# A change to a kernel

A Trainium2 kernel in raw Bass. Each change is traced through the code before it is run; then its result is given, and at the end why.

## The inputs

From the reference program:

~~~python
D_MODEL = 2048
BATCH = 1
SEQ = 256
DEPTH = 2
MLSTM_HEADS = 4
MLSTM_V_DIM = D_MODEL // (2 * MLSTM_HEADS)
MLSTM_QK_DIM = MLSTM_V_DIM // 2
MLSTM_CHUNK = 64
CONV_WIDTH = 4
HEAD_DIM = 64
ATTN_HEADS = D_MODEL // (2 * HEAD_DIM)
KV_HEADS = 4
WINDOW = 128
ATTN_BLOCK = WINDOW
D_FF = 4 * D_MODEL
NORM_EPS = 1e-6
N_MOD = 6
MLSTM_QK_W = MLSTM_HEADS * MLSTM_QK_DIM
MLSTM_V_W = MLSTM_HEADS * MLSTM_V_DIM
ATTN_Q_W = ATTN_HEADS * HEAD_DIM
ATTN_KV_W = KV_HEADS * HEAD_DIM
D_MIX = MLSTM_V_W + ATTN_Q_W
IN_SIZES = (MLSTM_QK_W, MLSTM_QK_W, MLSTM_V_W, MLSTM_V_W, MLSTM_HEADS, MLSTM_HEADS, ATTN_Q_W, ATTN_KV_W, ATTN_KV_W)
D_IN = sum(IN_SIZES)
N_A_LAYERS = DEPTH // 2
N_B_LAYERS = DEPTH - N_A_LAYERS
S5_WIDTH = D_MODEL
S5_GROUP = 16
S5_GROUPS = S5_WIDTH // S5_GROUP
S5_STATE = 64
DT_MIN = 1e-3
DT_MAX = 1e-1
FOX_HEAD_DIM = 128
FOX_HEADS = D_MODEL // FOX_HEAD_DIM
FOX_WIDTH = FOX_HEADS * FOX_HEAD_DIM
Q_BLOCK = 128
RMS_EPS = 1e-6
NEG_INF = -1e30
def setup_inputs(seed=0):
    out = dict(first_inputs(seed))
    for name, value in second_inputs(seed + 1).items():
        if name != "x":
            out[name + "_2"] = value
    return out
def setup_inputs(seed=0):
    import zlib
    import numpy as np
    out = dict(_drawn_inputs(seed))
    spreads = {}
    factors = {'conv_b': 8.0,
     'b_i': 8.0,
     'g_mlstm_head': 3.274,
     'norm_post_2': 3.005,
     's5_a_re_2': 8.0,
     's5_b_glu_2': 8.0,
     'kv_norm_2': 4.75}
    for name, (base, spread) in spreads.items():
        noise = np.random.default_rng([zlib.crc32(name.encode()), seed]).standard_normal(out[name].shape)
        drawn = base * np.exp(spread * noise) if base else spread * noise
        out[name] = jnp.asarray(drawn.astype(out[name].dtype))
    for name, factor in factors.items():
        out[name] = (out[name] * factor).astype(out[name].dtype)
    return out
~~~

## The kernel

This version passes the check below. Parts that the changes do not touch are left out, as marked.

~~~python
import numpy as np
from contextlib import ExitStack
import concourse.bass as bass
from concourse import mybir
F32 = mybir.dt.float32
F32R = mybir.dt.float32r
ALU = mybir.AluOpType
ACT = mybir.ActivationFunctionType
AX = mybir.AxisListType
P = 128
T = 256
KT = 16
D = 2048
BIG = -1e30
RING = 5
EPS = 1e-6
PRE_MIX, POST_MIX, PRE_MLP, POST_MLP, B_ADA, CONV_W, CONV_B, G_HEAD, G_ATT, SINK, GATE_B = (
    0, 16, 32, 48, 64, 160, 192, 200, 208, 216, 232)
PER_LAYER = 234
S5_PRE, S5_POST, S5_D, S5_BGLU, KV_G, FOX_PRE, FOX_POST, C_COL, KV_BF = (
    2 * PER_LAYER + n for n in (0, 16, 32, 48, 64, 80, 96, 112, 128))
N_PRM = 2 * PER_LAYER + 129
IDENT, NDIST, MASKT, MASKF, N_CST = 0, 128, 512, 640, 1024
SHIFT_A, SCALE_A, GATE_A, SHIFT_M, SCALE_M, GATE_M = range(6)
SLABS = [("ka", 0), ("gate", 0), ("va", 0),
         ("qa", 0), ("q", 0), ("k", 0), ("qa", 1), ("v", 0), ("v", 1), ("qa", 2), ("q", 1), ("k", 1),
         ("qa", 3), ("ka", 1), ("va", 1), ("qa", 4), ("v", 2), ("v", 3), ("qa", 5), ("q", 2), ("k", 2),
         ("qa", 6), ("v", 4), ("v", 5), ("qa", 7), ("v", 6), ("q", 3), ("k", 3), ("v", 7)]
SLABS += [("os", v) for v in range(8)]
AT_SLAB = {s: n for n, s in enumerate(SLABS)}
V_ORDER = {s: c for c, s in enumerate(s for s in SLABS if s[0] in ("va", "v"))}
AT_S = [AT_SLAB["k", h] + 3 for h in range(4)]
AT_V = [max(AT_S[h], AT_SLAB["v", 2 * h + 1]) + 3 for h in range(4)]
AT_HIGH = [max(AT_SLAB["os", 2 * h + 1] + 2, AT_V[3] + 1) for h in range(4)]
AT_G = AT_SLAB["gate", 0]
N_IN, N_LAYER = 37, 37 + 16 + 128
J_IN = [0, N_LAYER]
J_OUT = [37, N_LAYER + 37]
J_MLP = [53, N_LAYER + 53]
J_U = 2 * N_LAYER
J_Z, J_GLU, J_Y2, J_KV = J_U + 16, J_U + 32, J_U + 48, J_U + 64
J_FOX = J_KV + 33
J_Y3 = J_FOX + 32
N_SLABS = J_Y3 + 16
def up_slab(l, j, n):
    return J_MLP[l] + 32 * j + n
def down_slab(l, j, n):
    return J_MLP[l] + 32 * j + 16 + n
# ... lines 49 to 54 stand in the diff
          31, 32, 33, 33, 35, 36] + list(range(37, 51)) + spread(J_MLP[0] + 3, J_MLP[0] + 110, 82)
         + [J_IN[1] + n for n in (3, 4, 10, 15, 16, 18, 19, 24, 25, 29, 30, 31, 32, 33)]
         + [J_MLP[1] + n for n in (4, 6, 8)] + spread(J_MLP[1] + 19, J_MLP[1] + 31, 13))
TILES_AFTER = {}
for _i, _j in enumerate(AFTER):
    TILES_AFTER.setdefault(_j, []).append(32 + _i)
TURNS = [J_OUT[0], down_slab(0, 3, 0), J_OUT[1], down_slab(1, 3, 0), J_Y2, J_Y3]
SIDE = 3
IN_DIRECT = [18, 21, 24, 27, 30]
DIRECT = (list(range(RAMP)) + IN_DIRECT + [s + 16 + r for s in TURNS[:-1] for r in range(SIDE)]
          + [J_FOX, J_FOX + 1])
SPLIT = {j: j + 1 for j in range(RAMP + 1, N_SLABS - 1) if j + 1 not in DIRECT and (j not in DIRECT or j in IN_DIRECT)}
SPLIT[J_FOX - 1], SPLIT[J_FOX] = J_FOX + 2, J_FOX + 3
del SPLIT[J_FOX + 2]
GROUPS = [slice(0, 1), slice(1, 2), slice(2, 4), slice(4, 8), slice(8, 12), slice(12, 16)]
POS, TILE_POS, OUT_POS, LOADS = {}, {}, [], []
def _slab_next(j):
    POS[j] = len(LOADS)
    LOADS.append(("slab", j))
def _tile_next(t):
    TILE_POS[t] = len(LOADS)
    LOADS.append(("tile", t))
for _k in range(16):
    _tile_next(_k)
    _tile_next(16 + _k)
for _j in range(RAMP, N_SLABS):
    _slab_next(_j)
    for _t in TILES_AFTER.get(_j, []):
        _tile_next(_t)
    if _j == J_GLU + 1:
        for _c in range(8):
            OUT_POS.append(len(LOADS))
            LOADS.append(("out", _c))
FREE_AT, _n = [], 0
for _kind, _j in LOADS:
    _n += _kind == "tile" or _kind == "slab" and _j not in DIRECT
    FREE_AT.append(_n)
BANK_OF = [j if j < RAMP else j % 3 for j in range(N_SLABS)]
HI_AT, _n = [], 0
for _j in range(N_SLABS):
    _n += _j not in DIRECT
    HI_AT.append(_n)
PLACE_OF = [-1 if j in DIRECT else HI_AT[j] % 2 for j in range(N_SLABS)]
def before(j, of):
    return max([i for i in range(max(0, j - 8), j) if of[i] == of[j]], default=-1)
class Tally:
    def __init__(self, sem):
        self.sem, self.n = sem, 0
    def up(self):
        self.n += 1
        return 1
def build(nc, d, out):
    ctx = ExitStack()
    with ctx:
        base = (nc.sbuf_base + 63) // 64 * 64
        top = nc.sbuf_usable_end
        kb = 1024
        def at(name, shape, off, dt=F32):
            return nc.alloc_sbuf_tensor_at(name, (P, *shape), dt, offset=off)
        def psum(name):
            return ctx.enter_context(nc.psum_tensor(name, [P, 512], F32))
# ... lines 116 to 123 left out
        PRM = at("prm", (N_PRM,), o); o += (4 * N_PRM + 63) // 64 * 64
        MOD = at("mod", (12, 16), o); o += 768
# ... lines 126 to 148 left out
        TACC = at("tacc", (3, T), A0)
        TS = [at(f"ts{i}", (3, T), A0 + 3 * kb * (i + 1)) for i in range(3)]
# ... lines 151 to 188 left out
        YT = [m(f"yt{i}", (T,), 90 + i) for i in range(2)]
# ... lines 190 to 215 left out
        NB = m("nb", (16,), 82)
# ... lines 217 to 237 left out
        s_free = sem("s_free")
# ... lines 239 to 241 left out
        s_cst, s_prm, s_x, s_out = sem("s_cst"), sem("s_prm"), sem("s_x"), sem("s_out")
# ... lines 243 to 247 left out
        s_xs, s_xsum, s_rx = sem("s_xs"), sem("s_xsum"), sem("s_rx")
# ... lines 249 to 272 left out
        s_pa5, s_pd5 = sem("s_pa5"), sem("s_pd5")
        s_att, s_atr, s_atk = sem("s_att"), sem("s_atr"), sem("s_atk")
        s_cz, s_cb, s_cp, s_cc = sem("s_cz"), sem("s_cb"), sem("s_cp"), sem("s_cc")
        s_bt, s_k0m, s_k0, s_kst = sem("s_bt"), sem("s_k0m"), sem("s_k0"), sem("s_kst")
        s_abl, s_aq, s_ab, s_abk = sem("s_abl"), sem("s_aq"), sem("s_ab"), sem("s_abk")
        s_pb = [sem(f"s_pb{i}") for i in range(3)]
        s_ks = sem("s_ks")
        s_xq, s_hx, s_h0 = sem("s_xq"), sem("s_hx"), sem("s_h0")
        s_x8, s_step = sem("s_x8"), sem("s_step")
        s_zt, s_yq, s_yu, s_gel = (sem(f"s_{n}") for n in ("zt", "yq", "yu", "gel"))
        s_zz, s_gt2, s_os, s_yt = sem("s_zz"), sem("s_gt2"), sem("s_os"), sem("s_yt")
        s_gg, s_gh, s_gl, s_nb = sem("s_gg"), sem("s_gh"), sem("s_gl"), sem("s_nb")
        s_fd, s_fa, s_kt, s_kd = sem("s_fd"), sem("s_fa"), sem("s_kt"), sem("s_kd")
        s_fs, s_fm, s_fx, s_fp, s_ft, s_fc, s_fv, s_fo = (
            sem(f"s_{n}") for n in ("fs", "fm", "fx", "fp", "ft", "fc", "fv", "fo"))
        s_fz, s_fg, s_fh, s_fl = (sem(f"s_{n}") for n in ("fz", "fg", "fh", "fl"))
        def bc(ap, n):
            return ap.rearrange("p (a t) -> p a t", a=1).to_broadcast([ap.shape[0], n, ap.shape[1]])
        def over_c(ap):
            return ap.rearrange("p (g c) -> p g c", c=1).to_broadcast([ap.shape[0], ap.shape[1], 16])
        def by_step(ap):
            return ap.rearrange("p (j s) -> p s j", j=4)
        def in_fours(ap):
            return ap.rearrange("p (s j) -> p s j", j=4)
        def tensor(e):
            release = {}
            def claim(b):
                if b in release:
                    e.wait_ge(release[b][0], release[b][1])
                return BK[b]
            def mm(o_, l_, r_, start, stop):
                return e.matmul(o_, l_, r_, start=start, stop=stop, skip_group_check=True)
            def tr(o_, i_):
                n = i_.shape[0]
                return e.transpose(o_, i_, ident[0:n, 0:n])
            def slab(j, x, first=None, order=range(KT)):
                e.wait_ge(s_hi, HI_AT[j])
                e.wait_ge(s_ev, max(1, before(j, BANK_OF) + 1))
                bank, w = BK[BANK_OF[j]], PLACE_OF[j]
                for q, k in enumerate(order):
                    if first:
                        first(k)
                    mm(bank[:, :], WH[w][:, k, :], x(k).rearrange("p a t -> p (a t)"), q == 0, False)
                e.wait_ge(s_free, FREE_AT[POS[j]])
                for q, k in enumerate(order):
                    last = mm(bank[:, 0:T], WL[w][:, k, :], x(k)[:, 0, :], False, q == KT - 1)
                last.then_inc(s_slab, 1)
            def hx(k):
                return HX[:, k, :, :]
            def h_chunk(i):
                def first(k):
                    if k % 4 == 0:
                        e.wait_ge(s_hh, 4 * (i + 1) + k // 4 + 1)
                        e.wait_ge(s_hl, 4 * (i + 1) + k // 4 + 1)
                return first
            def c_everywhere():
                e.wait_ge(s_one, 1)
                e.wait_ge(s_c, 16)
                for b in range(4):
                    mm(BK[4 + b][:, :], ONES[0:1, 0:128], CROW[0:1, 512 * b:512 * b + 512], True, True).then_inc(s_crow, 1)
# ... lines 333 to 343 stand in the diff
                last.then_inc(s_slab, RAMP)
                for r in range(3, RAMP):
                    release[r] = (s_ev, r + 1)
            def side(i):
                j0 = TURNS[i] + 16
                e.wait_ge(s_ev, j0)
                places = [POS[j0 + r] for r in range(SIDE)]
                for p_ in places:
                    e.wait_ge(s_raw[p_ % RING], 16 * (p_ // RING + 1))
                for q in GROUPS:
                    for r in range(SIDE):
                        for k in range(q.start, q.stop):
                            if r == 0:
                                e.wait_ge(s_xh, 16 * i + k + 1)
                            c0 = 0 if k < 8 else T
                            last = mm(BK[BANK_OF[j0 + r]][:, c0:c0 + T], RAW[places[r] % RING][:, k, :], SQ[:, k, :],
                                      k % 8 == 0, k % 8 == 7)
                        if q.stop == KT:
                            last.then_inc(s_slab, 1)
            def unsplit(j, h):
                e.wait_ge(s_ev, before(j, BANK_OF) + 1)
                e.wait_ge(s_raw[POS[j] % RING], 16 * (POS[j] // RING + 1))
                for k in range(KT):
                    c0 = 0 if k < 8 else T
                    last = mm(BK[BANK_OF[j]][:, c0:c0 + T], RAW[POS[j] % RING][:, k, :], h[:, k, :], k % 8 == 0,
                              k % 8 == 7)
                last.then_inc(s_slab, 1)
            def x_sum():
                bank = claim(3)
                for k in range(KT):
                    e.wait_ge(s_xs, k + 1)
                    last = mm(bank[:, 0:T], ONES[:, 0:128], HF[:, k, :], k == 0, k == KT - 1)
                last.then_inc(s_xsum, 1)
                release[3] = (s_rx, 1)
            def y_sums(i):
                ones = ONES[:, 0:128]
                yy = claim(3)[:, 0:T]
                e.wait_ge(s_yadd, 14 * (i + 1))
                mm(yy, ones, TACC[:, 0, :], True, False)
                if i < 5:
                    xy = claim(4)
                    mm(xy[:, :], ones, TACC[:, 1:3, :].rearrange("p a t -> p (a t)"), True, False)
                e.wait_ge(s_ysq, 16 * i + 16)
                mm(yy, ones, TS[15 % 3][:, 0, :], False, True).then_inc(s_ysum, 1)
                release[3] = (s_ry, i + 1)
                if i < 5:
                    e.wait_ge(s_y2, 16 * i + 16)
                    e.wait_ge(s_t1, 16 * i + 16)
                    mm(xy[:, :], ones, TS[15 % 3][:, 1:3, :].rearrange("p a t -> p (a t)"), False, True).then_inc(s_xsum, 1)
                    release[4] = (s_sx, i + 1)
            def v_turned(l, i, src):
                kind, n = SLABS[i]
                bank = claim(5)
                e.wait_ge(s_ev, J_IN[l] + i + 1)
                tr(bank[:, 0:128], src[:, 0:128])
                tr(bank[:, 128:256], src[:, 128:256]).then_inc(s_vt, 1)
                c = 10 * l + V_ORDER[kind, n]
                release[5] = (s_vd, c + 1)
            def gates(l):
                bank = claim(5)
# ... lines 404 to 407 left out
            def scores(l, i):
# ... lines 409 to 411 left out
                halves = [(claim(3 + par), slice(64 * par, 64 * par + 64)) for par in range(2)]
# ... lines 413 to 426 left out
            def values(l, i):
# ... lines 428 to 432 left out
                for blk in range(2):
                    for par in range(2):
                        v = slice((2 * pair + par) * 64, (2 * pair + par) * 64 + 64)
                        a = slice(64 * par, 64 * par + 64)
# ... lines 437 to 461 left out
            def m_values(l, h):
# ... lines 463 to 466 left out
                for i in range(2):
                    v = slice(256 * h + 128 * i, 256 * h + 128 * i + 128)
# ... lines 469 to 507 left out
            def first_out(l, mixed):
# ... lines 509 to 512 left out
                for part in (list(range(8, 16)) + list(range(4)), range(4, 8)):
# ... lines 514 to 516 left out
                    e.wait_ge(s_free, FREE_AT[POS[j]])
# ... lines 518 to 566 left out
            def s5_tables(m):
# ... lines 568 to 575 left out
                for n in range(3):
                    for g in range(4):
                        if m == 40 + 16 * n + 3 * g:
# ... lines 579 to 582 left out
                            for i in range(4):
                                for ri in range(2):
                                    for w in range(4):
                                        rows = slice(32 * w, 32 * w + 32)
# ... lines 587 to 590 left out
            def s5_inputs(q):
# ... lines 592 to 597 left out
                for ri in range(2):
                    for i in range(4):
                        for w in range(4):
                            rows = slice(32 * w, 32 * w + 32)
# ... lines 602 to 606 left out
            def s5_outputs(q):
# ... lines 608 to 612 left out
                for n in range(3):
                    for w in range(4):
                        rows = slice(32 * w, 32 * w + 32)
# ... lines 616 to 618 left out
                for j in range(4):
                    for ri in range(2):
                        for w in range(4):
                            rows = slice(32 * w, 32 * w + 32)
# ... lines 623 to 628 left out
            def third():
# ... lines 630 to 634 left out
                for n in range(16):
                    slab(J_Z + n, hx)
# ... lines 637 to 643 left out
                for n in range(16):
                    slab(J_GLU + n, hx, None if n else passed)
# ... lines 646 to 676 left out
            def f_values(h):
                bank, tf, v = claim(7), PF[h % 3], slice(128 * h, 128 * h + 128)
# ... lines 679 to 716 left out
        def scalar(e):
# ... lines 718 to 730 left out
            def half(j, dst, rows=slice(0, P), scale=1.0):
# ... lines 732 to 739 left out
            def x_rms_first():
# ... lines 741 to 745 left out
                rsqrt(RS[:, :], BK[3][:, 0:T], D, LN0[:, :], s_rx)
            def to_h_first(c, shift):
                q = slice(4 * c, 4 * c + 4)
# ... lines 749 to 759 left out
            def y_parts(i, n, gg):
                y, ts = YT[n % 2][:, :], TS[n % 3] if n else TACC
# ... lines 762 to 767 left out
                act(ts[:, 0, :], y, ACT.Square).then_inc(s_ysq, 1)
                if i < 5:
                    act(ts[:, 2, :], y, ACT.Square, scale=gg[:, n:n + 1]).then_inc(s_y2, 1)
# ... lines 771 to 779 left out
            def to_h(i, scale, shift=None):
                e.wait_ge(s_ry, i + 1)
                e.wait_ge(s_sx, i + 1)
                rsqrt(RS[:, :], SX[:, :], D, LN[i][:, :], s_rx)
                def chunk(c):
                    q = slice(4 * c, 4 * c + 4)
# ... lines 786 to 800 left out
            def mixer_half(l, n):
                kind, i = SLABS[n]
                j = J_IN[l] + n
                if kind == "gate":
                    half(j, GT[0:36, :], slice(0, 36))
# ... lines 806 to 843 left out
            def att_exp(l, i):
# ... lines 845 to 848 left out
                for par in range(2):
# ... lines 850 to 852 left out
                    for blk, s in ((0, slice(0, 256)), (1, slice(256, 384))):
                        n = 2 * par + blk
                        act(t_[:, s], t_[:, s], ACT.Exp, scale=0.125, bias=nm[:, n:n + 1], accum_out=rs[:, n:n + 1])
                    last = act(es[:, 2 * par:2 * par + 2], nm[:, 2 * par:2 * par + 2], ACT.Exp,
                               bias=PRM[:, at_:at_ + 1])
                last.then_inc(s_ex, 1)
            def att_probs(l, i):
# ... lines 860 to 863 left out
                for par in range(2):
                    t_ = TA[i % 2][par]
                    for n, q in ((0, slice(0, 256)), (1, slice(256, 384))):
# ... lines 867 to 887 left out
            def att_high(l):
                for g in range(2):
                    e.wait_ge(s_qn, 2 * l + g + 1)
                    for k in range(4 * g, 4 * g + 4):
                        c = PER_LAYER * l + G_ATT + k
                        last = act(QA[:, k, :], QA[:, k, :], ACT.Copy, scale=PRM[:, c:c + 1])
                    last.then_inc(s_ag, 1)
                    e.wait_ge(s_ag, 2 * l + g + 1)
                    q = slice(4 * g, 4 * g + 4)
# ... lines 897 to 927 left out
            def m_high(l, h):
                q = slice(2 * h, 2 * h + 2)
# ... lines 930 to 992 left out
            def s5_parameters(m):
# ... lines 994 to 1009 left out
                for n in range(4):
# ... lines 1011 to 1017 left out
                    if m in (b, b + 1):
                        rows, c = slice(64 * (m - b), 64 * (m - b) + 64), slice(16 * (m - b), 16 * (m - b) + 16)
# ... lines 1020 to 1125 left out
            def z_tanh(n):
                if n:
                    e.wait_ge(s_zz, n)
                e.wait_ge(s_ev, J_Z + n + 1)
                act(ZT[:, :], Z[:, n, :], ACT.Tanh, scale=0.5).then_inc(s_zt, 1)
            def glu_half(n):
                if n >= 2:
                    e.wait_ge(s_gl, 17 + n - 2)
                half(J_GLU + n, ZF[n % 2][:, :])
            def glu_tanh(n):
                e.wait_ge(s_nb, 1)
                e.wait_ge(s_ev, J_GLU + n + 1)
                act(ZF[n % 2][:, :], ZF[n % 2][:, :], ACT.Tanh, scale=0.5, bias=NB[:, n:n + 1]).then_inc(s_gt2, 1)
# ... lines 1139 to 1141 left out
            def third():
                to_h(3, PRM[:, S5_PRE:S5_PRE + 16])
# ... lines 1144 to 1150 left out
                for n in range(17):
# ... lines 1152 to 1155 left out
                    if n:
                        half(J_Z + n - 1, Z[:, n - 1, :])
                    next_high(J_Z + n)
# ... lines 1159 to 1171 left out
                for n in range(16):
                    if n:
                        glu_half(n - 1)
                    if n:
                        next_high(J_GLU + n)
# ... lines 1177 to 1180 left out
                for n in range(16):
# ... lines 1182 to 1189 left out
                    if n:
                        y_parts(4, n - 1, PRM[:, S5_POST:S5_POST + 16])
                y_half(4, 15, 0.25)
                y_parts(4, 15, PRM[:, S5_POST:S5_POST + 16])
                y_rms(4)
            def kv_half(n):
                if n == 0:
                    half(J_KV, CN[0:16, :], slice(0, 16))
# ... lines 1198 to 1213 left out
            def f_exp(h):
# ... lines 1215 to 1219 left out
                for c, q in ((0, slice(0, 256)), (1, slice(256, 384))):
# ... lines 1221 to 1233 left out
            def fourth():
                to_h(4, PRM[:, KV_G:KV_G + 16])
# ... lines 1236 to 1243 left out
                for c in range(4):
                    q = slice(4 * c, 4 * c + 4)
# ... lines 1246 to 1256 left out
                for n in range(16):
# ... lines 1258 to 1265 left out
                    if n:
                        y_parts(5, n - 1, PRM[:, FOX_POST:FOX_POST + 16])
                y_half(5, 15, 0.5)
                y_parts(5, 15, PRM[:, FOX_POST:FOX_POST + 16])
# ... lines 1270 to 1277 left out
            e.wait_ge(s_prm, 16)
# ... lines 1279 to 1288 left out
        def vector(e):
            own, own4 = Tally(s_v), Tally(s_x8)
            def settled(ins):
                ins.then_inc(s_v, own.up())
                e.wait_ge(s_v, own.n)
            def tt(o_, a_, b_, op):
                return e.tensor_tensor(o_, a_, b_, op)
            def ts(o_, a_, s1, s2, op0, op1=None):
                if op1 is None:
                    return e.tensor_scalar(o_, a_, s1, None, op0)
                return e.tensor_scalar(o_, a_, s1, s2, op0, op1)
# ... lines 1300 to 1308 left out
            def low(j):
# ... lines 1310 to 1313 left out
                tt(WL[w][:, :, :], RAW[POS[j] % RING][:, :, :], WH[w][:, :, :].bitcast(F32),
                   ALU.subtract).then_inc(s_free, 1)
            def next_low(j):
                for t in TILES_AFTER.get(j, []):
                    tile(t)
                if j in SPLIT:
                    low(SPLIT[j])
            def tile(t):
                p, k = divmod(t, 16)
                l, piece = PIECES[p]
                place = TILE_POS[t]
                raw = RAW[place % RING][:, :, :].rearrange("p a b -> p (a b)")
                e.wait_ge(s_raw[place % RING], 16 * (place // RING + 1))
                stt(raw, raw, 0.5, CB[:, :], ALU.mult, ALU.mult, MOD[:, 6 * l + piece, k:k + 1]).then_inc(s_free, 1)
                if p > 1 and k == 15:
                    e.wait_ge(s_free, FREE_AT[place])
                    ended(p, slice(0, 16)).then_inc(s_mod, 1)
            def ended(p, q):
                l, piece = PIECES[p]
                col_ = MOD[:, 6 * l + piece, q]
                b0 = PER_LAYER * l + B_ADA + 16 * piece
                last = tt(col_, col_, PRM[:, b0 + q.start:b0 + q.stop], ALU.add)
                if piece in (SCALE_A, SCALE_M):
                    settled(last)
                    g = PER_LAYER * l + (PRE_MIX if piece == SCALE_A else PRE_MLP)
                    last = stt(col_, col_, 1.0, PRM[:, g + q.start:g + q.stop], ALU.add, ALU.mult)
                if piece in (GATE_A, GATE_M):
                    settled(last)
                    g = PER_LAYER * l + (POST_MIX if piece == GATE_A else POST_MLP)
                    last = tt(col_, col_, PRM[:, g + q.start:g + q.stop], ALU.mult)
                return last
# ... lines 1345 to 1347 left out
            def scaled(k, gs, first=False):
                stt((HF if first else SQ)[:, k, :], X[:, k, :], gs[:, k:k + 1], RS[:, :], ALU.mult,
                    ALU.mult).then_inc(s_hs, 1)
            def h_chunk_low(i, c):
                q = slice(4 * c, 4 * c + 4)
# ... lines 1353 to 1366 left out
            def gate(i):
                if i < 4:
                    return modulation(i // 2, GATE_M if i % 2 else GATE_A)
                return PRM[:, S5_POST:S5_POST + 16]
            def y_add(i, n):
                q = slice(0, 1 if i == 5 else 3)
# ... lines 1373 to 1380 left out
            def y_slab(i, n):
# ... lines 1382 to 1385 left out
                next_low(TURNS[i] + n)
                if n == 15:
                    y_add(i, 14)
            def x_new(i):
# ... lines 1390 to 1392 left out
                if i < 5:
# ... lines 1394 to 1399 left out
                    ts(SX[:, :], SX[:, :], 0.0, None, ALU.max).then_inc(s_sx, 1)
# ... lines 1401 to 1409 left out
                def normed(g, q):
                    e.wait_ge(s_rx, i + 2)
# ... lines 1412 to 1421 left out
            def gate_taken(l):
# ... lines 1423 to 1430 left out
                ts(gi, gi, PRM[0:4, b0:b0 + 1], None, ALU.add)
                ts(gf, gf, PRM[0:4, b0 + 1:b0 + 2], None, ALU.add).then_inc(s_gd, 1)
            def gates_scanned(l):
# ... lines 1434 to 1440 left out
                ts(GR[0:4, 0, :], gf, -1.0, None, ALU.mult)
# ... lines 1442 to 1454 left out
            def conv(l, i, s):
# ... lines 1456 to 1461 left out
                settled(ts(co, cv[:, 0:T], PRM[:, w0:w0 + 1], PRM[:, b0:b0 + 1], ALU.mult, ALU.add))
                for t in range(1, 3):
                    settled(stt(co, cv[:, t:t + T], PRM[:, w0 + t:w0 + t + 1], co, ALU.mult, ALU.add))
                stt(co, cv[:, 3:3 + T], PRM[:, w0 + 3:w0 + 4], co, ALU.mult, ALU.add).then_inc(s_cv, 1)
# ... lines 1466 to 1469 left out
            def att_max(l, i):
# ... lines 1471 to 1484 left out
                for par in range(2):
                    for n, q in ((0, slice(0, 256)), (1, slice(256, 384))):
                        last = e.tensor_reduce(mx[:, 2 * par + n:2 * par + n + 1], TA[i % 2][par][:, q], AX.X, ALU.max)
                settled(last)
                for par in range(2):
                    at_ = 16 * l + (2 * pair + par) * 4 + i % 4
                    last = ts(nm[:, 2 * par:2 * par + 2], mx[:, 2 * par:2 * par + 2], -0.125,
# ... lines 1492 to 1506 left out
            def att_normed(l):
                e.wait_ge(s_ar, l + 1)
                for g in range(2):
                    q = slice(4 * g, 4 * g + 4)
                    tt(QA[:, q, :], QA[:, q, :], bc(ARS[:, :], 4), ALU.mult).then_inc(s_qn, 1)
            def att_low(l):
                for g in range(2):
                    q = slice(4 * g, 4 * g + 4)
# ... lines 1515 to 1540 left out
            def m_normed(l, h):
                e.wait_ge(s_hr, 4 * l + h + 1)
                e.wait_ge(s_hn, 4 * l + h + 1)
                for n in range(2):
                    c = PER_LAYER * l + G_HEAD + 2 * h + n
                    last = stt(MF[:, 2 * h + n, :], HN[:, n, :], PRM[:, c:c + 1], DN[:, :], ALU.mult, ALU.mult)
# ... lines 1547 to 1556 left out
            def m_low(l, h):
                q = slice(2 * h, 2 * h + 2)
# ... lines 1559 to 1613 left out
            def s5_parameters(n):
# ... lines 1615 to 1620 left out
                if n == 9:
# ... lines 1622 to 1624 left out
                    for dst, add in ((sn, 0.0), (cs, float(np.pi / 2))):
                        settled(ts(t8, th, add, 1.0 / two_pi, ALU.add, ALU.mult))
                        settled(ts(t8, t8, magic, None, ALU.add))
                        settled(ts(t8, t8, -magic, None, ALU.add))
# ... lines 1629 to 1631 left out
                        settled(ts(dst, dst, add, top_, ALU.add, ALU.min))
                        last = ts(dst, dst, -top_, None, ALU.max)
                    last.then_inc(s_pd5, 1)
                if n == 11:
# ... lines 1636 to 1639 left out
                    ts(arr, cs, -1.0, None, ALU.add)
# ... lines 1641 to 1661 left out
                if n == 14:
# ... lines 1663 to 1666 left out
                    settled(ts(a2i, t10, 2.0, None, ALU.mult))
# ... lines 1668 to 1673 left out
                if n == 15:
# ... lines 1675 to 1679 left out
                    ts(TAB4[:, 1, 0, :], t10, 2.0, None, ALU.mult)
                    ts(TAB4[:, 1, 1, :], t10, -2.0, None, ALU.mult).then_inc(s_pd5, 1)
                if n == 18:
# ... lines 1683 to 1689 left out
                    ts(TAB8[:, 1, 0, :], t10, 2.0, None, ALU.mult)
                    ts(TAB8[:, 1, 1, :], t10, -2.0, None, ALU.mult).then_inc(s_pd5, 1)
# ... lines 1692 to 1697 left out
                for k in range(3):
                    b = 40 + 16 * k
                    if b <= n < b + 4:
                        g = slice(32 * ((n - b) // 2), 32 * ((n - b) // 2) + 32)
# ... lines 1702 to 1725 left out
            def layer(l):
                for n in range(0 if l else RAMP, N_IN):
# ... lines 1728 to 1741 left out
                    next_low(J_IN[l] + n)
# ... lines 1743 to 1753 left out
                for j in range(4):
                    for n in range(16):
# ... lines 1756 to 1761 left out
                        next_low(up_slab(l, j, n))
                        if l == 1:
                            s5_parameters(32 * j + n)
                    for n in range(16):
# ... lines 1766 to 1773 left out
                        else:
                            next_low(down_slab(l, j, n))
# ... lines 1776 to 1786 left out
            def times_a4(c, first, n):
                g = slice(8 * c, 8 * c + 8)
# ... lines 1789 to 1794 left out
                    e.wait_ge(s_x8, done)
                settled(tt(S4[:, :, :, 0:n], P4[:, 0, :, :, 0:n], P4[:, 1, ::-1, :, 0:n], ALU.add))
            def combined(c):
                e.wait_ge(s_hx, 8 * c + 8)
                times_a4(c, 1, 32)
                g = slice(8 * c, 8 * c + 8)
                tt(H[:, :, g, 2:65:2], H[:, :, g, 2:65:2], S4[:, :, :, :], ALU.add).then_inc(s_x8, own4.up())
            def scan(s):
                if s == 1:
                    e.wait_ge(s_x8, 8)
                    e.wait_ge(s_pd5, 5)
                else:
                    e.wait_ge(s_step, 3 * (s - 1))
                src = H[:, :, :, 2 * s].rearrange("p (a r) g -> p a r g", a=1).to_broadcast([P, 2, 2, 64])
                tt(PR[:, :, :, :], TAB8, src, ALU.mult).then_inc(s_step, 1)
                e.wait_ge(s_step, 3 * s - 2)
                tt(SS[:, :, :], PR[:, 0, :, :], PR[:, 1, ::-1, :], ALU.add).then_inc(s_step, 1)
                e.wait_ge(s_step, 3 * s - 1)
                dst = H[:, :, :, 2 * s + 2]
                tt(dst, dst, SS[:, :, :], ALU.add).then_inc(s_step, 1)
            def filled(c):
                if c == 0:
                    e.wait_ge(s_step, 3 * 31)
                times_a4(c, 2, 31)
                g = slice(8 * c, 8 * c + 8)
                tt(H[:, :, g, 3:64:2], H[:, :, g, 3:64:2], S4[:, :, :, 0:31], ALU.add).then_inc(s_x8, own4.up())
            def s5_out(q):
                e.wait_ge(s_yq, q + 1)
                stt(U[:, q, :], U[:, q, :], PRM[:, S5_D + q:S5_D + q + 1], BK[3 + q % 5][:, 0:256],
                    ALU.mult, ALU.add).then_inc(s_yu, 1)
            def split(q):
                e.wait_ge(s_gh, q + 1)
                tt(in_fours(HX[:, q, 1, :]), by_step(U[:, q, :]), in_fours(HX[:, q, 0, :].bitcast(F32)),
                   ALU.subtract).then_inc(s_gl, 1)
            def z_gated(n):
                e.wait_ge(s_zt, n + 1)
                stt(Z[:, n, :], ZT[:, :], 1.0, Z[:, n, :], ALU.add, ALU.mult).then_inc(s_zz, 1)
            def glu_gated(n):
                zf = ZF[n % 2][:, :]
                e.wait_ge(s_gt2, n + 1)
                settled(stt(in_fours(zf), in_fours(zf), 1.0, by_step(U[:, n, :]), ALU.add, ALU.mult))
                tt(zf, zf, Z[:, n, :], ALU.mult).then_inc(s_gg, 1)
            def glu_low(n):
                e.wait_ge(s_gh, 17 + n)
                tt(GO[:, n, 1, :], ZF[n % 2][:, :], GO[:, n, 0, :].bitcast(F32), ALU.subtract).then_inc(s_gl, 1)
            def third():
                for n in range(16):
                    if n:
                        u_joined(n - 1)
                    if n == 1:
                        e.wait_ge(s_slab, J_U + SIDE)
                        e.wait_ge(s_cb, 4)
                        e.memset(H[:, :, :, 0], 0.0).then_inc(s_h0, 1)
                    next_low(J_U + n)
                    if n == 5:
                        combined(0)
                    if n >= 6 and n % 2 == 0:
                        combined(n // 2 - 2)
                steps = 0
                for n in range(17):
                    if n:
# ... lines 1856 to 1874 stand in the diff
                    if c >= 2:
                        split(2 * c - 4)
                        split(2 * c - 3)
                for n in range(16):
                    if n:
                        joined(J_GLU + n - 1, ZF[(n - 1) % 2][:, :])
                    if n >= 2:
                        glu_gated(n - 2)
                    if n:
                        next_low(J_GLU + n)
                    if n >= 2:
                        glu_low(n - 2)
                for n in range(16):
                    if n == 0:
                        joined(J_GLU + 15, ZF[1][:, :])
                        glu_gated(14)
                        glu_low(14)
                        glu_gated(15)
                        glu_low(15)
                    else:
                        joined(J_Y2 + n - 1, YT[(n - 1) % 2][:, :], 0.25)
                    y_slab(4, n)
                joined(J_Y2 + 15, YT[1][:, :], 0.25)
                x_new(4)
            def f_taken():
                e.wait_ge(s_half, J_KV + 1)
                tt(CG[0:16, :], BK[BANK_OF[J_KV]][0:16, 0:T], CN[0:16, :], ALU.add).then_inc(s_ev, 1)
                e.wait_ge(s_ev, J_KV + 1)
                ts(CG[0:16, :], CG[0:16, :], PRM[0:16, KV_BF:KV_BF + 1], None, ALU.add).then_inc(s_fd, 1)
            def f_scanned():
                cg, cn = CG[0:16, :], CN[0:16, :]
                e.wait_ge(s_fa, 1)
                settled(stt(cg, cg, 0.0, cn, ALU.min, ALU.subtract))
                settled(e.tensor_tensor_scan(cn, ONES[0:16, :], cg, 0.0, ALU.mult, ALU.add))
                settled(ts(cn, cn, -(128.0 ** 0.5), None, ALU.mult))
                settled(e.memset(CNR[0:48, :].bitcast(F32), 0.0))
                settled(e.tensor_copy(CNR[0:16, :], cn))
                tt(CNR[32:48, :], cn, CNR[0:16, :].bitcast(F32), ALU.subtract).then_inc(s_fd, 1)
            def v_turned(v):
                e.wait_ge(s_kt, v + 1)
                e.tensor_copy(VF[:, :, 128 * v:128 * v + 128],
                              BK[3 + v % 2][:, 0:256].rearrange("p (a f) -> p a f", a=2)).then_inc(s_kd, 1)
            def f_max(h):
                s = h % 2
                x4, tf = XF[:, 4 * s:4 * s + 4], TF[s]
                if h >= 2:
                    e.wait_ge(s_fx, h - 1)
                e.wait_ge(s_fs, h + 1)
                settled(tt(tf[:, :], BK[3 + s][:, 0:384], CST[:, MASKF:MASKF + 384], ALU.add))
                e.tensor_reduce(x4[:, 0:1], tf[:, 0:256], AX.X, ALU.max)
                settled(e.tensor_reduce(x4[:, 1:2], tf[:, 256:384], AX.X, ALU.max))
                ts(x4[:, 0:2], x4[:, 0:2], -(128.0 ** -0.5), None, ALU.mult).then_inc(s_fm, 1)
            def f_probs(h):
                s = h % 2
                x4, pf = XF[:, 4 * s:4 * s + 4], PF[h % 3]
                e.wait_ge(s_fx, h + 1)
                settled(e.reciprocal(x4[:, 2:4], x4[:, 2:4]))
                ts(pf[:, 0:256], pf[:, 0:256], x4[:, 2:3], None, ALU.mult)
                ts(pf[:, 256:384], pf[:, 256:384], x4[:, 3:4], None, ALU.mult).then_inc(s_fp, 1)
            def f_copied(h):
                e.wait_ge(s_ft, h + 1)
                e.tensor_copy(PF[h % 3][:, :], BK[5 + h % 2][:, 0:384]).then_inc(s_fc, 1)
            def f_out(h):
                e.wait_ge(s_fv, h + 1)
                e.tensor_copy(QF[:, h, :], BK[7][:, 0:256]).then_inc(s_fo, 1)
            def f_gated(n):
# ... lines 1941 to 1948 left out
            def fourth():
                for n in range(33):
                    if n == 1:
                        f_taken()
                    elif 2 <= n <= 17:
                        joined(J_KV + n - 1, KF[:, n - 2, :])
                    elif n:
                        joined(J_KV + n - 1, FV[n % 2][:, :])
                    next_low(J_KV + n)
                    if n == 3:
                        f_scanned()
                    if 1 <= n <= 16:
                        scaled(n - 1, PRM[:, FOX_PRE:FOX_PRE + 16])
                    if n >= 19:
                        v_turned(n - 19)
                joined(J_KV + 32, FV[1][:, :])
                for c in range(4):
                    h_chunk_low(5, c)
                for n in range(32):
                    if n:
                        joined(J_FOX + n - 1, QF[:, n - 1, :] if n <= 16 else ZZ[:, n - 17, :])
                    next_low(J_FOX + n)
                    if n < 2:
                        v_turned(14 + n)
                    if n >= 18:
                        f_low(n - 18)
                    if n >= 17:
                        f_gated(n - 17)
                    for h in range(16):
                        if n == h + 6:
                            f_out(h)
                        if n == h + 5:
                            f_copied(h)
                        if n == h + 3:
                            f_probs(h)
                        if n == h + 2:
                            f_max(h)
                for n in range(16):
                    if n == 0:
                        joined(J_FOX + 31, ZZ[:, 15, :])
                        f_low(14)
                        f_gated(15)
                        f_low(15)
                    else:
                        joined(J_Y3 + n - 1, YT[(n - 1) % 2][:, :], 0.5)
                    y_slab(5, n)
                joined(J_Y3 + 15, YT[1][:, :], 0.5)
                x_new(5)
            e.memset(ONES[:, :], 1.0).then_inc(s_one, 1)
            e.memset(TINY, 1e-30).then_inc(s_one, 1)
            e.memset(EPSC, EPS).then_inc(s_one, 1)
            e.memset(GRR[0:36, :, :].bitcast(F32), 0.0).then_inc(s_one, 1)
            for b in range(4):
                e.wait_ge(s_ct0, b + 1)
                q = slice(512 * b, 512 * b + 512)
                stt(CB[:, q], CTANH[:, q], 1.0, BK[4 + b][:, :], ALU.add, ALU.mult).then_inc(s_cb0, 1)
            e.wait_ge(s_cb0, 4)
            gs, sh = MOD[:, SCALE_A, :], MOD[:, SHIFT_A, :]
            for k in range(KT):
                tile(k)
# ... lines 2009 to 2024 stand in the diff
                s0 = PER_LAYER * l + SINK
                settled(ts(MINUS_SINKS[:, 16 * l:16 * l + 16], PRM[:, s0:s0 + 16], -1.0, None, ALU.mult))
            h_chunk_low(-1, 3)
            low(RAMP)
            low(RAMP + 1)
            layer(0)
            layer(1)
            third()
            fourth()
        def source(j):
            for l in range(2):
                if j < J_OUT[l]:
                    return d["w_in"][l, j - J_IN[l]]
                if j < J_MLP[l]:
                    return d["w_out"][l, j - J_OUT[l]]
                if j < J_MLP[l] + 128:
                    part, n = divmod(j - J_MLP[l], 32)
                    return d["w_up"][l, 16 * part + n] if n < 16 else d["w_down"][l, 16 * part + n - 16]
            for first, name in ((J_Y3, "fox_w_out"), (J_FOX, "fox_w_in"), (J_KV, "kv_w"), (J_Y2, "s5_w_out"),
                                (J_GLU, "s5_w_glu"), (J_U, "s5_w_in")):
                if j >= first:
                    return d[name][j - first]
        def sync(e):
            def load(place, src):
                if place >= RING:
                    kind, n = LOADS[place - RING]
                    if kind == "out":
                        e.wait_ge(s_yq, 2 * n + 2)
                    elif kind == "slab" and n in DIRECT:
                        e.wait_ge(s_slab, n + 1)
                    else:
                        e.wait_ge(s_free, FREE_AT[place - RING])
                dst = RAW[place % RING][:, :, :].rearrange("p a b -> p (a b)")
                e.dma_start(dst, src).then_inc(s_raw[place % RING], 16)
            def load_b(q):
                if q >= 3:
                    e.wait_ge(s_xq, 4 * (q - 2))
                e.dma_start(PB[q % 3][:, 0, :, :], d["s5_b"][q]).then_inc(s_pb[q % 3], 16)
                e.dma_start(PB[q % 3][:, 1:4, :, :], ab_keep[q]).then_inc(s_pb[q % 3], 16)
            def others(j):
                if j == J_MLP[1] + 6:
                    e.wait_ge(s_slab, J_MLP[1] + SIDE)
                    e.dma_start(AP_[:, 0:3, :], d["s5_ap"]).then_inc(s_tab, 16)
                    e.dma_start(CR[:, :, :, :], d["s5_c"]).then_inc(s_tab, 16)
                if j == J_U + 6:
                    e.wait_ge(s_slab, J_U)
                    e.wait_ge(s_abk, 256)
                    for q in range(3):
                        load_b(q)
                if j == J_U + 10:
                    e.wait_ge(s_kst, 48)
                    e.dma_start(KS[:, :, :, :], k_keep).then_inc(s_ks, 16)
                for q in range(3, 16):
                    if j == J_U + q + 5:
                        load_b(q)
            e.dma_start(CROW[0:1, :], d["c_row"]).then_inc(s_c, 16)
            for place, (kind, n) in enumerate(LOADS):
                if place in (10, 20):
                    for r in range(3 * (place // 20), 3 * (place // 20) + 3):
                        e.dma_start(RAMPW[r][:, :, :].rearrange("p a b -> p (a b)"), source(r)).then_inc(s_rampw[r], 16)
# ... lines 2085 to 2094 left out
                if place == 4:
                    e.dma_start(PRM[:, :], d["prm"]).then_inc(s_prm, 16)
# ... lines 2097 to 2145 left out
def layout(i):
# ... lines 2147 to 2189 left out
    for off, v in ((S5_PRE, i["norm_pre_2"][0]), (S5_POST, i["norm_post_2"][0]), (S5_D, i["s5_d_2"][0]),
                   (S5_BGLU, i["s5_b_glu_2"][0]), (KV_G, i["kv_norm_2"]), (FOX_PRE, i["norm_pre_2"][1]),
# ... lines 2192 to 2229 left out
~~~

## The check

Each version is built for the chip and then run in the instruction-level simulator with its race detector on. The run must end, and the outputs must be finite and agree with the reference within bounds. A version can fail by a data race, a semaphore race, a deadlock, NaN or inf, wrong values, a read of memory that it has not written, or a refusal by the build. The simulator fills memory that was never written with NaN and refuses most reads of bytes that still belong to an earlier tile.

## Change 1, to the kernel above

~~~diff
--- before.py
+++ after.py
@@ -49,6 +49,7 @@
 PIECES = [(0, SCALE_A), (0, SHIFT_A), (0, GATE_A), (0, SCALE_M), (0, SHIFT_M), (0, GATE_M),
           (1, SCALE_A), (1, SHIFT_A), (1, GATE_A), (1, SCALE_M), (1, SHIFT_M), (1, GATE_M)]
 RAMP = 6
+RAMP_STEPS = [slice(0, 4), slice(4, 8), slice(8, 12), slice(12, 14), slice(14, 16)]
 def spread(first, last, n):
     return [first + (last - first) * i // (n - 1) for i in range(n)]
 AFTER = ([8, 9, 10, 11, 12, 13, 14, 15, 16, 16, 17, 18, 19, 19, 20, 21, 22, 22, 23, 24, 25, 25, 26, 27, 28, 29, 30, 31,
@@ -333,11 +334,11 @@
                     release[4 + b] = (s_cb0, b + 1)
             def ramp():
                 banks = [claim(BANK_OF[r]) for r in range(RAMP)]
-                for c in range(4):
+                for q in RAMP_STEPS:
                     for r in range(RAMP):
-                        if c == 0:
+                        if q.start == 0:
                             e.wait_ge(s_rampw[r], 16)
-                        for k in range(4 * c, 4 * c + 4):
+                        for k in range(q.start, q.stop):
                             e.wait_ge(s_hf, k + 1)
                             c0 = 0 if k < 8 else T
                             last = mm(banks[r][:, c0:c0 + T], RAMPW[r][:, k, :], HF[:, k, :], k % 8 == 0, k % 8 == 7)
@@ -1856,19 +1857,24 @@
                         joined(J_Z + n - 1, Z[:, n - 1, :])
                     else:
                         u_joined(15)
-                    next_low(J_Z + n)
+                    if n < 16:
+                        next_low(J_Z + n)
                     if n in (0, 2):
                         combined(6 + n // 2)
                     if n >= 3:
                         for _ in range(min(3 if n < 8 else 2, 31 - steps)):
                             steps += 1
                             scan(steps)
-                    if n:
+                    if 0 < n < 16:
                         z_gated(n - 1)
-                ts(NB[:, :], PRM[:, S5_BGLU:S5_BGLU + 16], 0.5, None, ALU.mult).then_inc(s_nb, 1)
                 for c in range(10):
                     if c < 8:
                         filled(c)
+                    if c == 0:
+                        z_gated(15)
+                        ts(NB[:, :], PRM[:, S5_BGLU:S5_BGLU + 16], 0.5, None, ALU.mult).then_inc(s_nb, 1)
+                    if c == 1:
+                        next_low(J_GLU)
                     if 1 <= c < 9:
                         s5_out(2 * c - 2)
                         s5_out(2 * c - 1)
@@ -2009,16 +2015,16 @@
                 tile(16 + k)
                 if k % 4 == 0 and k:
                     h_chunk_low(-1, k // 4 - 1)
-                if k % 4 == 3:
-                    q = slice(k - 3, k + 1)
-                    e.wait_ge(s_prm, 16)
-                    e.wait_ge(s_free, FREE_AT[TILE_POS[16 + k]])
-                    ended(0, q)
-                    settled(ended(1, q))
-                    if k == 3:
-                        e.wait_ge(s_rx, 1)
-                    for i in range(k - 3, k + 1):
-                        scaled(i, gs, True)
+                for q in RAMP_STEPS:
+                    if k == q.stop - 1:
+                        e.wait_ge(s_prm, 16)
+                        e.wait_ge(s_free, FREE_AT[TILE_POS[16 + k]])
+                        ended(0, q)
+                        settled(ended(1, q))
+                        if k == 3:
+                            e.wait_ge(s_rx, 1)
+                        for i in range(q.start, q.stop):
+                            scaled(i, gs, True)
             e.wait_ge(s_cst, 16)
             tt(PK[:, :], ident[:, 0:16], ident[:, 32:48], ALU.add).then_inc(s_pk, 1)
             for l in range(2):
~~~

### Trace

1. Hunks in order.
 - Hunk 1 adds the module-level list `RAMP_STEPS`, five slices over the 16 k-tiles.
 - Hunk 2 makes the matmul order of `ramp()` follow those slices. It touches PSUM banks 0 to 5, `HF`, `RAMPW`, `s_rampw`, `s_hf` and `s_slab`.
 - Hunk 3 is in the vector `third()`. `next_low(J_Z + 16)`, which is `next_low(J_GLU)`, moves to `c == 1`. `z_gated(15)` and the write of `NB` move behind `filled(0)`. It touches `WL`, `RAW`, `Z`, `ZT`, `NB`, `s_free`, `s_zz` and `s_nb`.
 - Hunk 4 makes the vector prologue finish modulation columns and scale `HF` in the same five slices. It touches `MOD`, `HF`, `s_v` and `s_hs`.

2. Hunk 1. The slices are 0:4, 4:8, 8:12, 12:14, 14:16. They cover 0..15 once and in order. The name is defined before `build` runs. No memory grows.

3. Hunk 2, first trip: `q.start == 0` holds only for the first slice, so each `s_rampw[r]` wait to 16 comes before the first matmul on that `RAMPW[r]`. That guard matches the old `c == 0`.
 Middle trip, slice 8:12: k = 8 has `k % 8 == 0`, a start in columns T..2T of the bank. The Trainium skill's PSUM page states that `first_mm` clears the written bits of the whole bank over the quadrants written. Does this cut an open group? The columns 0..T group stopped at k = 7, in slice 4:8 for the same r, so it takes no more matmuls. It does not.
 Slices 12:14 and 14:16: k = 12, 13, 14, 15 carry no start, and k = 15 is the stop. For each bank the k order is still 0..15. The final `last` is r = 5, k = 15, and matmuls complete in program order by the TensorE page, so `last.then_inc(s_slab, RAMP)` still signals all six banks.

4. Does PE wait for something produced later than before? It waits `s_hf >= k + 1` per k. For r = 0, slice 12:14 it needs 14, where the old order needed 16 before moving to r = 1. The demand is weaker, so no cycle is made. The producer of `s_hf` (the scalar code near `to_h_first`) is partly left out, but a producer that signals in fours only makes PE wait longer.

5. Hunk 4 by hand. `k == q.stop - 1` fires at k = 3, 7, 11, 13, 15, once each.
 At k = 3, q = 0:4: wait `s_prm`, wait `FREE_AT[TILE_POS[19]]`, `ended(0, q)`, `settled(ended(1, q))`, wait `s_rx >= 1`, then `scaled` 0..3. This is the old sequence.
 At k = 13, q = 12:14: the columns read are 12 and 13 of `SCALE_A` and `SHIFT_A`. Their accumulating writers are `tile(12)`, `tile(28)`, `tile(13)`, `tile(29)`. `LOADS` alternates `_tile_next(_k)` and `_tile_next(16 + _k)`, so TILE_POS[29] = 27 and FREE_AT[27] = 28. All four are among the 28 increments waited for. The same-engine read-after-write is thus covered by a semaphore, as the VectorE page demands.
 At k = 15, q = 14:16: FREE_AT[31] = 32, covering `tile(14)`, `tile(30)`, `tile(15)`, `tile(31)`.

6. Does `ended` handle a two-wide slice? `col_ = MOD[:, 6 * l + piece, q]` is [128, 2]. The PRM slice is `b0 + q.start : b0 + q.stop`, width 2, and so is the `g` slice. No column is processed twice, which would have added the bias twice.
 `ended(0, q)` settles its add before the `stt`. That `stt` is followed by the `ended(1, q)` add and its settle on the same in-order queue, and only then does `scaled` read `gs[:, k:k + 1]`. One group more means two more increments of `s_v`. `own.n` counts them, so later waits by `Tally` shift with them. Every printed wait on `s_v` is in `settled`.

7. Can scalar see an unfinished shift column? `scaled(i, ...)` signals `s_hs` after `settled(ended(1, q))` for the same i, so a reader waiting for `s_hs` count i + 1 has column i final. Vector later writes columns 14 and 15 while scalar may read 12 and 13; these are different bytes.
 `HF` held the input of `x_sum`. Its PE read of all 16 tiles precedes `s_xsum`, and the `s_rx >= 1` wait at k = 3 covers every later `scaled`. The lines inside `to_h_first` are left out, but `s_hs` still reaches every count in the same k order.
 `h_chunk_low(-1, k // 4 - 1)` at k = 4, 8, 12 follows `scaled` of 0..3, 4..7, 8..11, as before. At k = 12 it handles chunk 2, untouched by the finer split.

8. Hunk 3, counting calls. `z_gated(n - 1)` for 0 < n < 16 gives 0..14, and `c == 0` gives 15: sixteen in all, in order. `next_low(J_Z + n)` for 0..15, then `next_low(J_GLU)` at c = 1. The GLU loop has `if n: next_low(J_GLU + n)`, so J_GLU is called once. `s_free` order is unchanged.

9. Is `z_gated(15)` able to run? It waits `s_zt >= 16`. `z_tanh(15)` waits `s_zz >= 15`, given by `z_gated(14)` at n = 15, and `s_ev >= J_Z + 16`, given by the joined call at n = 16. Both precede `filled(0)`. `filled(0)` waits `s_step >= 93`. The scans are 3 each at n = 3..7 (15) and 2 each at n = 8..15 (16), 31 in total, so 93 comes from vector's own past.

10. Does later `low(J_GLU + 1)` starve someone whom vector awaits? Sync loads the "out" pieces right after slab J_GLU + 1. Out 3 reuses the slot of J_GLU, whose `low` came from `next_low(J_Z + 15)`. Out 4 reuses the slot of J_GLU + 1, so it waits for this `low`. Before it vector runs only `filled(0)`, `z_gated(15)`, `NB` and `filled(1)`, none of which wait for `s_yq`. `s5_out(0)` comes after `next_low(J_GLU)` in the c = 1 body. Out 0 to out 3 need no more than `low(J_GLU)`. No cycle there.
 What does the `low` itself need? The raw load of J_GLU + 1 reuses the slot of J_Z + 12, freed long before. The high half comes from scalar's `next_high(J_Z + n)` at n = 16, a call whose place is unchanged. The body of `next_high` and the opening waits of `low` are left out; the reused places `WH`/`WL` were last read by slab J_Z + 15, which needs only vector work of n <= 15.

11. Does slab J_GLU on PE need the moved `low`? It needs `FREE_AT[POS[J_GLU]]`, met at n = 15. Slab J_GLU + 1 needs the moved one, met at c = 1, while its operands are split only up to c = 9.

12. Orders that were implied before: `s_x8` from `filled(0)` no longer implies `z_gated(15)` or `NB`. The taker of that chain on another engine is PE's output stage, seen here through `s_yq`, and PE writes PSUM only; `z_gated` touches SBUF `Z` and `ZT`. `s_yu` from `s5_out(0)` still follows both. `glu_tanh` waits `s_nb >= 1`, set at c = 0, well before any GLU slab. `NB` was already live across every `filled`, so a later write cannot newly collide with `P4` or `S4`. The between-op reads in `filled(1)` keep their own `s_x8` waits.

13. Weighing: no printed line yields a fault. The riskiest change is the delayed `low(J_GLU + 1)`, on which the out 4 load depends; it closes because `if c == 1: next_low(J_GLU)` stands ahead of the first `s5_out`. Residual doubt lies in the omitted scalar lines around `to_h_first` and `next_high`. The forecast is a pass.

Verdict before the run: it passes the check (chance of passing: 90 in 100).

### Result

The version passed the check. It also gave the right result on a Trainium2 chip.

## Why change 1 passed

A near version deadlocked:

~~~text
DeadlockException: Deadlock detected!
simulate(): machine quiescent with 23 timeline(s) still parked — deadlock:
  core 0 I-11795: parked on SemWait { wait: SyncWait { sync_type: semaphore, id: 227, ant_name: Some("s_yq"), wait_mode: sem_ge_imm, wait_value: Some(9), wait_reg: None }, receive_overhead_ns: 7 }
  core 0 I-1430: parked on SemWait { wait: SyncWait { sync_type: semaphore, id: 105, ant_name: Some("s_free"), wait_mode: sem_ge_imm, wait_value: Some(565), wait_reg: None }, receive_overhead_ns: 0 }
[cut]
~~~

From that version to this one:

~~~diff
--- before.py
+++ after.py
@@ -1874,4 +1874,6 @@
                         z_gated(15)
                         ts(NB[:, :], PRM[:, S5_BGLU:S5_BGLU + 16], 0.5, None, ALU.mult).then_inc(s_nb, 1)
+                    if c == 1:
+                        next_low(J_GLU)
                     if 1 <= c < 9:
                         s5_out(2 * c - 2)
@@ -1880,5 +1882,4 @@
                         split(2 * c - 4)
                         split(2 * c - 3)
-                next_low(J_GLU)
                 for n in range(16):
                     if n:
~~~

The delicate place is the ring of five `RAW` slots around the "out" loads. `LOADS` puts eight `("out", c)` entries right after slab `J_GLU + 1`, so out 4 lands in that slab's slot. `load` then waits `s_free` for `FREE_AT[place - RING]`. Counted from the code, that value is 192 tiles plus 390 slabs from `RAMP` to `J_GLU + 1`, less 17 direct ones: 565.

Only `low(J_GLU + 1)`, reached through `next_low(J_GLU)`, raises `s_free` to 565. In this version `if c == 1:` runs it before the first `s5_out`, so out 4 can load.

The near version ran `next_low(J_GLU)` after the whole `c` loop. Its message shows waits for `s_free` >= 565 and `s_yq` >= 9. The first is the load of out 4, likely on sync. The second is `s5_out(8)`, which waits `q + 1` at `c == 5`, likely on vector. Output 8 likely needs out 4, since a chunk is freed at `2 * n + 2`; the body of `s5_outputs` is left out. Vector would then wait for PE, PE for the load, and the load for a `low` that stands later in vector's own program. The rule, from the code, is that a release must precede, on its engine, any wait that depends on the freed slot.

The trace in hindsight. The forecast was right. Step 10 decided it: it found that out 4 reuses the slot of `J_GLU + 1` and that `next_low(J_GLU)` precedes every `s5_out`; the near run's 565 and 9 fit that chain. Recounted values hold: 31 scans giving 93, place 27 with `FREE_AT` 28, and slot reuse from `J_Z + 12`. Step 4 (producer of `s_hf`), step 7 (inside `to_h_first`), step 10 (`next_high`, the opening of `low`) and step 12 (PE's output stage) rested in part on left-out lines. The result settles the doubts about `to_h_first` and `next_high` for this schedule: the run ended with right values, on the chip too.

To carry over. When a call that frees a ring slot is moved later on an engine, compute which load reuses that slot and check that the call still precedes the engine's first wait whose result needs that load.
